# A change to a kernel

A Trainium2 kernel in raw Bass. Each change is traced through the code before it is run; then its result is given, and at the end why.

## The inputs

From the reference program:

~~~python
D_MODEL = 2048
BATCH = 1
SEQ = 256
DEPTH = 2
N_MIXERS = 2
FOX_HEADS = 16
FOX_HEAD_DIM = D_MODEL // FOX_HEADS
RET_HEADS = 8
RET_QK_DIM = D_MODEL // RET_HEADS
RET_V_DIM = 2 * RET_QK_DIM
D_FF = 4 * D_MODEL
Q_BLOCK = 128
RET_CHUNK = 128
RMS_EPS = 1e-6
ROPE_BASE = 10000.0
N_FOX = (DEPTH + 1) // 2
N_RET = DEPTH // 2
kernel_name = "fox_retnet_hybrid_trunk"
_drawn_inputs = setup_inputs
def setup_inputs(seed: int = 0) -> dict:
    key = jax.random.key(seed)
    ks = jax.random.split(key, 24)
    D = D_MODEL
    def w(k, shape, fan_in):
        return jax.random.normal(k, shape, jnp.float32) * (fan_in ** -0.5)
    def gain(k, shape):
        return 1.0 + 0.05 * jax.random.normal(k, shape, jnp.float32)
    fd = FOX_HEADS * FOX_HEAD_DIM
    rk = RET_HEADS * RET_QK_DIM
    rv = RET_HEADS * RET_V_DIM
    return {
        "x": jax.random.normal(ks[0], (BATCH, SEQ, D), jnp.float32),
        "fox_norm": gain(ks[1], (N_FOX, D)),
        "fox_wq": w(ks[2], (N_FOX, D, fd), D),
        "fox_wk": w(ks[3], (N_FOX, D, fd), D),
        "fox_wv": w(ks[4], (N_FOX, D, fd), D),
        "fox_wf": w(ks[5], (N_FOX, D, FOX_HEADS), D),
        "fox_bf": jax.random.uniform(ks[6], (N_FOX, FOX_HEADS), jnp.float32, 1.0, 5.0),
        "fox_wo": w(ks[7], (N_FOX, fd, D), fd),
        "ret_norm": gain(ks[8], (N_RET, D)),
        "ret_wq": w(ks[9], (N_RET, D, rk), D),
        "ret_wk": w(ks[10], (N_RET, D, rk), D),
        "ret_wv": w(ks[11], (N_RET, D, rv), D),
        "ret_wg": w(ks[12], (N_RET, D, rv), D),
        "ret_gn": gain(ks[13], (N_RET, rv)),
        "ret_wo": w(ks[14], (N_RET, rv, D), rv),
        "mlp_norm": gain(ks[15], (DEPTH, D)),
        "mlp_up": w(ks[16], (DEPTH, D, D_FF), D),
        "mlp_down": w(ks[17], (DEPTH, D_FF, D), D_FF),
        "final_norm": gain(ks[18], (D,)),
    }
def setup_inputs(seed=0):
    import zlib
    import numpy as np
    out = dict(_drawn_inputs(seed))
    spreads = {}
    factors = {'ret_gn': 3.155}
    for name, (base, spread) in spreads.items():
        noise = np.random.default_rng([zlib.crc32(name.encode()), seed]).standard_normal(out[name].shape)
        drawn = base * np.exp(spread * noise) if base else spread * noise
        out[name] = __import__('jax').numpy.asarray(drawn.astype(out[name].dtype))
    for name, factor in factors.items():
        out[name] = (out[name] * factor).astype(out[name].dtype)
    return out
~~~

## The kernel

This version passes the check below. Parts that the changes do not touch are left out, as marked.

~~~python
from contextlib import ExitStack
import concourse.bass as bass
from concourse import mybir
from concourse.alu_op_type import AluOpType as ALU
F32 = mybir.dt.float32
F32R = mybir.dt.float32r
ACT = mybir.ActivationFunctionType
AX_X = mybir.AxisListType.X
P = 128
D = 2048
S = 256
TOKS = S // P
NB = 512
KT = D // P
PER_SLOT = 2
SLOTS = KT // PER_SLOT
SW = PER_SLOT * NB
RAW = 4
QUADS = D // NB
FOX_HEADS, FOX_DIM = 16, 128
HPG = NB // FOX_DIM
GROUPS = FOX_HEADS // HPG
RET_HEADS, RET_QK, RET_V = 8, 256, 512
RET_HALF = RET_HEADS // 2
D_FF = 8192
SUPER = D_FF // D
EPS = 1e-6
MASKED = -3e38
# ... lines 29 to 34 stand in the diff
C_COS = C_MASK + 3 * P
# ... lines 36 to 40 left out
class Tally:
    def __init__(self, *names):
        self.base = dict.fromkeys(names, 0)
        self.off = dict.fromkeys(names, 0)
    def __call__(self, name, more=0):
        base, off = self.base[name], self.off[name] + more
        return off if isinstance(base, int) and base == 0 else base + off
    def up(self, name, by=1):
        self.off[name] += by
    def loop(self, eng, n, body, **per_round):
        before, start = dict(self.base), dict(self.off)
        with eng.Fori(0, n) as i:
            for k, d in per_round.items():
                self.base[k] = i * d + before[k]
            body(i)
        moved = {k: self.off[k] - start[k] for k in self.off if self.off[k] != start[k]}
        assert moved == per_round, (moved, per_round)
        for k, d in per_round.items():
            self.base[k] = before[k]
            self.off[k] = start[k] + n * d
def build_trunk(nc, x, w_stream, gain_t, gains, gn, wf, bf, consts, decay, out):
    with ExitStack() as ctx:
        def sb(name, cols, dt=F32, parts=P):
            return ctx.enter_context(nc.sbuf_tensor(name, [parts, cols], dt))
        def sem(name):
            return ctx.enter_context(nc.semaphore(name))
# ... lines 67 to 74 stand in the diff
        gain = sb("gain", D)
        gain_cols = sb("gain_cols", KT)
        stage = [sb(f"stage{t}", NB) for t in range(TOKS)]
        evac = [sb(f"evac{t}", NB) for t in range(TOKS)]
        wf_split = sb("wf_split", max(WF_COLS + P - 2 * FOX_HEADS, 6 * P), F32R)
# ... lines 80 to 88 left out
        at = [0]
# ... lines 90 to 95 left out
        inv_ms = cols(TOKS)
# ... lines 97 to 115 left out
        gate_rows = scratch[0:2 * FOX_HEADS, 4352:4352 + S]
# ... lines 117 to 123 stand in the diff
        decay_t = cut(3456, 384)
# ... lines 125 to 130 stand in the diff
        tr = [bank(f"tr{t}") for t in range(TOKS)]
        sc = [bank(f"sc{b}") for b in range(2)]
        mix = [bank(f"mix{b}") for b in range(2)]
        raw_in = [sem(f"raw_in{r}") for r in range(RAW)]
        hi_made = sem("hi_made")
        lo_made = sem("lo_made")
        w_used = sem("w_used")
        acc_done = pair("acc_done")
        acc_out = pair("acc_out")
        staged = pair("staged")
        tr_done = pair("tr_done")
        tr_hi = pair("tr_hi")
        tr_out = pair("tr_out")
# ... lines 144 to 151 left out
        squared = sem("squared")
# ... lines 153 to 165 left out
        inner_made = sem("inner_made")
        v_hi_made = pair("v_hi_made")
        mixed = sem("mixed")
        gsq, gmean_made, groot_made, grstd_made = (sem(n) for n in (
# ... lines 170 to 175 stand in the diff
            if not (isinstance(value, int) and value <= 0):
                eng.wait_ge(s, value)
# ... lines 178 to 218 left out
        def _(pool):
            pool.memset(wf_split[:, WF_COLS:].bitcast(F32), 0.0).then_inc(zeros_set, 1)
# ... lines 221 to 227 stand in the diff
                for t in range(TOKS):
                    wait(pool, staged[t], last_use[n])
                pool.dma_start(gain[:, :], gains[n]).then_inc(gain_in, 16)
            pool.wait_ge(lo_made, SLOTS)
# ... lines 232 to 239 stand in the diff
                pool.dma_start(decay_t, decay[bass.ds(T("head"), 1)].rearrange("o p n -> (o p) n")
                               ).then_inc(table_in, 16)
                pool.dma_start(gn_t, gn[bass.ds(T("head"), 1)].rearrange("o p n -> (o p) n")
# ... lines 243 to 287 stand in the diff
                wait(pe, tr_out[tok], T(f"tr{tok}"))
                for j in range(NB // P):
                    m = pe.transpose(tr[tok][:, j * P:(j + 1) * P], stage[tok][:, j * P:(j + 1) * P], ident)
                m.then_inc(tr_done[tok], 1)
                T.up(f"tr{tok}")
            def run_block(lhs, mid0=None, mid1=None, fresh=False):
                product(lhs, 0, 0, 5, fresh)
                if mid0:
                    mid0()
                product(lhs, 0, 5, 8)
                product(lhs, 1, 0, 4, fresh)
# ... lines 299 to 306 stand in the diff
                pe.wait_ge(x0_in[n] if tok == 0 else x1_in, 16)
                wait(pe, tr_out[n % 2], T(f"tr{n % 2}"))
# ... lines 309 to 317 left out
            def forget_gate():
                pe.wait_ge(wf_made, 1)
                pe.wait_ge(zeros_set, 2)
# ... lines 321 to 330 stand in the diff
                rows = 2 * FOX_HEADS
# ... lines 332 to 359 left out
            def transpose_probs(j):
                b = mix[j % 2]
                pe.wait_ge(probs_made, T("group") * HPG + (j + 1))
                if j >= 2:
                    pe.wait_ge(pT_out, T("group") * HPG + (j - 1))
                for part in range(3):
# ... lines 366 to 372 stand in the diff
                    v_cols = slice(j * FOX_DIM, (j + 1) * FOX_DIM)
                    o = tr[tok][:, j * P:(j + 1) * P]
# ... lines 375 to 389 left out
            def v_block():
# ... lines 391 to 407 left out
                T.up("group")
# ... lines 409 to 415 stand in the diff
            batch_of_x(1, 0)
# ... lines 417 to 423 left out
            product(xT, 0, 4, 8, fresh="by quads")
            product(xT, 1, 4, 7, fresh="by quads")
# ... lines 426 to 432 stand in the diff
                turn_gate()
            def group_and_k(i):
                run_block(xT, k_pending, q_own_and_cum)
                v_block()
                run_block(xT, mix_pending, k_own)
# ... lines 438 to 468 stand in the diff
                    pe.wait_ge(tr_out[t], T(f"tr{t}"))
                q = [qkT[:, dd * S:(dd + 1) * S] for dd in range(2)]
# ... lines 471 to 476 left out
                T.up("ret_head")
# ... lines 478 to 484 stand in the diff
                    pe.matmul(mix[t][:, :], inner_hi[:, c], v_lo[v_t], start=False, stop=False)
# ... lines 486 to 492 left out
            def ret_head(i):
                ret_v_and_gate(i)
# ... lines 495 to 540 stand in the diff
                act.activation(evac[tok][:, :], h[:, bass.ds(quad * NB + tok * D, NB)], ACT.Square,
                               accum_out=sumsq[:, bass.ds(quad + tok * QUADS, 1)]).then_inc(squared, 1)
# ... lines 543 to 549 left out
            def x_hi(tok, n):
                T.up(f"tr{n % 2}")
# ... lines 552 to 559 stand in the diff
            x_hi(0, 1)
# ... lines 561 to 586 left out
            def proj(scale, dst):
                acc_to(0, stage[0][:, :], ACT.Copy, factor(0, scale))
                split(0, 2)
                batch_qk(0, dst)
# ... lines 591 to 597 stand in the diff
                b, p = 2 * (j % 2), probs[j % 2]
# ... lines 599 to 605 left out
            def q_and_v(g):
# ... lines 607 to 615 left out
                probs_T(2)
# ... lines 617 to 629 stand in the diff
            act.wait_ge(norm_made, 1)
            proj(rstd, kT)
            act.wait_ge(gate_zed, 1)
# ... lines 633 to 687 stand in the diff
                    act.wait_ge(norm_made, 4)
                    for n in range(QUADS // 2, QUADS):
                        c = y[:, D + n * NB:D + (n + 1) * NB]
                        act.activation(c, c, ACT.Copy, scale=rstd_tok[:, 1:2]).then_inc(scaled_act, 1)
# ... lines 692 to 697 left out
            def ret_head(i):
# ... lines 699 to 701 left out
# ... lines 702 to 718 stand in the diff
                act.wait_ge(gmean_made, T("ret_head", 1))
# ... lines 720 to 739 stand in the diff
                dve.wait_ge(dve_step, T("step"))
            def split(first, last, block0=False):
                for s in range(first, last):
                    dve.wait_ge(hi_made, s + 1 if block0 else T("block") * SLOTS + (SLOTS + s + 1))
# ... lines 744 to 754 stand in the diff
                                  gain[:, bass.ds(quad * NB, NB)], ALU.mult).then_inc(staged[tok], 1)
# ... lines 756 to 770 left out
            def x_lo(tok, n):
                T.up(f"hi{n % 2}")
# ... lines 773 to 781 stand in the diff
# ... lines 782 to 813 left out
            def normalised(j):
# ... lines 815 to 818 left out
                dve.tensor_scalar(p[:, P:3 * P], p[:, P:3 * P], row_inv[:, b + 1:b + 2], None,
                                  ALU.mult).then_inc(probs_made, 1)
            def k_part(middle=None):
                split(0, 5)
# ... lines 823 to 829 stand in the diff
            def log_sigmoid():
# ... lines 831 to 837 left out
                for t in range(TOKS):
                    f_cols = slice(t * FOX_HEADS, (t + 1) * FOX_HEADS)
# ... lines 840 to 845 left out
            def q_and_v(g):
# ... lines 847 to 858 left out
                dve.scalar_tensor_tensor(negc[low, 0:P], sc[0][low, P:2 * P], -1.0, negc[low, 0:P].bitcast(F32),
# ... lines 860 to 866 stand in the diff
# ... lines 867 to 870 left out
# ... lines 871 to 881 stand in the diff
            k_part(gate_rows_out)
            log_sigmoid()
# ... lines 884 to 893 stand in the diff
                else:
                    ins = dve.scalar_tensor_tensor(h_cols, acc[tok][:, :], scale[:, tok:tok + 1], h_cols,
                                                   ALU.mult, ALU.add)
                ins.then_inc(acc_out[tok], 1)
# ... lines 898 to 957 stand in the diff
# ... lines 958 to 965 left out
            def gated_out(tok):
                dve.wait_ge(gated[tok], T("ret_head", 1))
                dve.scalar_tensor_tensor(stage[tok][:, :], mix[tok][:, :], grstd[:, tok:tok + 1], gate_r[tok],
                                         ALU.mult, ALU.mult).then_inc(staged[tok], 1)
            def ret_head(i):
                rotated(0)
# ... lines 972 to 978 stand in the diff
                                             ALU.mult, ALU.subtract).then_inc(acc_out[tok], 1)
# ... lines 980 to 985 left out
                dve.tensor_tensor(inner_lo, inner, inner_hi.bitcast(F32), ALU.subtract).then_inc(inner_made, 1)
# ... lines 987 to 1008 stand in the diff
                c = slice(t * D + n * NB, t * D + (n + 1) * NB)
                return dve.tensor_tensor(y[:, c], h[:, c], gain[:, n * NB:(n + 1) * NB], ALU.mult)
# ... lines 1011 to 1023 stand in the diff
                dve.tensor_scalar(mean_eps_tok[:, col], mean_tok[:, col], 1.0 / D, EPS, ALU.mult,
                                  ALU.add).then_inc(mean_made, 1)
                dve.wait_ge(root_made, T("mixer_norm", 1 + t))
# ... lines 1027 to 1031 left out
def weight_stream(fox_wk, fox_wq, fox_wv, fox_wo, ret_wq, ret_wk, ret_wv, ret_wg, ret_wo, mlp_up, mlp_down):
    import numpy as np
    stream = np.empty((BLOCKS, SLOTS, P, PER_SLOT, NB), np.float32)
    count = 0
    def put(*parts):
        nonlocal count
        at = 0
        for w in parts:
            n = w.shape[1]
# ... lines 1041 to 1050 stand in the diff
        for w in (fox_wk, fox_wq, fox_wv):
# ... lines 1052 to 1117 left out
    ins = [nc.dram_tensor(f"in_{n}", v.shape, F32, kind="ExternalInput").ap() for n, v in arrays.items()]
# ... lines 1119 to 1122 left out
~~~

## The check

Each version is built for the chip and then run in the instruction-level simulator with its race detector on. The run must end, and the outputs must be finite and agree with the reference within bounds. A version can fail by a data race, a semaphore race, a deadlock, NaN or inf, wrong values, a read of memory that it has not written, or a refusal by the build. The simulator fills memory that was never written with NaN and refuses most reads of bytes that still belong to an earlier tile.

## Change 1, to the kernel above

~~~diff
--- before.py
+++ after.py
@@ -29,6 +29,8 @@
 FOX_BLOCKS = GROUPS * 3 + QUADS
 MLP_BLOCKS = SUPER * 2 * QUADS
 RET_BLOCKS = 2 * (RET_HALF * 3 + QUADS)
+UPS = NB // P
+MLP_ACC = SUPER * QUADS * 3
 WF_COLS = KT * 2 * FOX_HEADS
 BLOCKS = FOX_BLOCKS + RET_BLOCKS + 2 * MLP_BLOCKS
 C_ID, C_TRI, C_ONE, C_MASK = 0, P, 2 * P, 3 * P
@@ -67,8 +69,7 @@
         def pair(name):
             return [sem(f"{name}{t}") for t in range(TOKS)]
         h = sb("h", TOKS * D)
-        xT_hi, xT_lo = sb("xT_hi", TOKS * D, F32R), sb("xT_lo", TOKS * D, F32R)
-        aT_hi, aT_lo = sb("aT_hi", TOKS * D, F32R), sb("aT_lo", TOKS * D, F32R)
+        xT, aT = sb("xT", 2 * TOKS * D, F32R), sb("aT", 2 * TOKS * D, F32R)
         raw = sb("raw", RAW * SW)
         w_hi, w_lo = sb("w_hi", SLOTS * SW, F32R), sb("w_lo", SLOTS * SW, F32R)
         const = sb("const", C_END)
@@ -117,7 +118,8 @@
         log_f = sb("log_f", TOKS * FOX_HEADS)
         bias_f = cut(3840 + 32 * 6, FOX_HEADS)
         qkT = cut(0, 4 * S)
-        v_hi, v_lo = ([part[:, (t + 1) * D - NB:(t + 1) * D] for t in range(TOKS)] for part in (aT_hi, aT_lo))
+        v_hi, v_lo = ([aT[:, (KT - NB // P) * 2 * S + (c * TOKS + t) * NB:][:, 0:NB] for t in range(TOKS)]
+                      for c in range(2))
         gate_r = [cut(2048 + t * NB, NB) for t in range(TOKS)]
         inner = cut(3072, 384)
         inner_hi, inner_lo = wf_split[:, 0:3 * P], wf_split[:, 3 * P:6 * P]
@@ -125,6 +127,14 @@
         gn_t = cut(3840, RET_V)
         rot = cut(4352, 4 * S)
         y = raw
+        def piece(buf, kt, part, tok=None):
+            start = (2 * kt + part) * S
+            return buf[:, start:start + S] if tok is None else buf[:, start + tok * P:start + (tok + 1) * P]
+        def quad_of(buf, quad, part, tok):
+            view = buf[:, :].rearrange("p (k c s) -> p k c s", k=KT, c=2)
+            return view[:, bass.ds(quad * (NB // P), NB // P), part, tok * P:(tok + 1) * P]
+        def by_kt(tile):
+            return tile[:, :].rearrange("p (k s) -> p k s", k=NB // P)
         def bank(name):
             return ctx.enter_context(nc.psum_tensor(name, [P, NB], F32))
         acc = [bank(f"acc{t}") for t in range(TOKS)]
@@ -170,6 +180,7 @@
             "gsq", "gmean_made", "groot_made", "grstd_made"))
         gated = pair("gated")
         scaled_dve, scaled_act = sem("scaled_dve"), sem("scaled_act")
+        low_out, up_squared, up_hi, up_made = (sem(n) for n in ("low_out", "up_squared", "up_hi", "up_made"))
         stored = sem("stored")
         block = ctx.enter_context(nc.Block())
         def wait(eng, s, value):
@@ -221,7 +232,7 @@
             pool.memset(log_f_group[:, :], 0.0).then_inc(zeros_set, 1)
             pool.dma_start(bias_f, bf).then_inc(bias_in, 16)
             fox_staged = QUADS
-            mlp_staged = SUPER * QUADS + QUADS
+            mlp_staged = QUADS
             ret_staged = RET_HEADS * 2 + QUADS
             last_use = [0, fox_staged, fox_staged + mlp_staged, fox_staged + mlp_staged + ret_staged]
             def load_gain(n):
@@ -232,8 +243,8 @@
             load_gain(0)
             load_gain(1)
             load_gain(2)
-            T = Tally("head", "block")
-            T.up("block", FOX_BLOCKS + MLP_BLOCKS)
+            T = Tally("head", "acc")
+            T.up("acc", FOX_BLOCKS + MLP_ACC)
             def head(i):
                 wait(pool, inner_made, T("head"))
                 wait(pool, gated[1], T("head"))
@@ -243,45 +254,48 @@
                                ).then_inc(table_in, 16)
                 pool.wait_ge(table_in, T("head") * 32 + 32)
                 for t in range(TOKS):
-                    pool.wait_ge(acc_out[t], T("block") + 3)
+                    pool.wait_ge(acc_out[t], T("acc") + 3)
                     pool.tensor_tensor(gate_r[t], gate_r[t], gn_t, ALU.mult).then_inc(gated[t], 1)
                 T.up("head")
-                T.up("block", 3)
+                T.up("acc", 3)
             head(0)
-            T.loop(pool, RET_HALF - 1, head, head=1, block=3)
-            T.up("block", QUADS)
-            T.loop(pool, RET_HALF, head, head=1, block=3)
+            T.loop(pool, RET_HALF - 1, head, head=1, acc=3)
+            T.up("acc", QUADS)
+            T.loop(pool, RET_HALF, head, head=1, acc=3)
             load_gain(3)
         @block.tensor
         def _(pe):
-            T = Tally("block", "tr0", "tr1", "staged0", "staged1", "group", "ret_head")
+            T = Tally("block", "acc", "up", "tr0", "tr1", "staged0", "staged1", "group", "ret_head")
+            def next_block():
+                T.up("block")
+                T.up("acc")
             def product(lhs, tok, first, last, fresh=False):
-                hi_t, lo_t = lhs
                 for s in range(first, last):
                     if s == 0:
-                        wait(pe, acc_out[tok], T("block"))
+                        wait(pe, acc_out[tok], T("acc"))
                         if fresh is True:
                             pe.wait_ge(tr_out[tok], T(f"tr{tok}"))
                     if fresh == "by quads" and s * PER_SLOT % (NB // P) == 0:
                         n = s * PER_SLOT // (NB // P)
                         pe.wait_ge(tr_out[n % 2], (tok * QUADS + n) // 2 + 1)
+                    if fresh == "by ups":
+                        pe.wait_ge(up_made, T("up") - KT + (s + 1) * PER_SLOT)
                     if tok == 0:
                         pe.wait_ge(lo_made, T("block") * SLOTS + (s + 1))
                     for kk in range(PER_SLOT):
                         kt = s * PER_SLOT + kk
-                        x_cols = slice(tok * D + kt * P, tok * D + (kt + 1) * P)
+                        hi, lo = piece(lhs, kt, 0, tok), piece(lhs, kt, 1, tok)
                         w_cols = slot_cols(s, kk)
-                        pe.matmul(acc[tok][:, :], hi_t[:, x_cols], w_hi[:, w_cols], start=(kt == 0), stop=False)
-                        pe.matmul(acc[tok][:, :], hi_t[:, x_cols], w_lo[:, w_cols], start=False, stop=False)
-                        m = pe.matmul(acc[tok][:, :], lo_t[:, x_cols], w_hi[:, w_cols], start=False,
-                                      stop=(kt == KT - 1))
+                        pe.matmul(acc[tok][:, :], hi, w_hi[:, w_cols], start=(kt == 0), stop=False)
+                        pe.matmul(acc[tok][:, :], hi, w_lo[:, w_cols], start=False, stop=False)
+                        m = pe.matmul(acc[tok][:, :], lo, w_hi[:, w_cols], start=False, stop=(kt == KT - 1))
                     if s == SLOTS - 1:
                         m.then_inc(acc_done[tok], 1)
                     elif tok == TOKS - 1:
                         m.then_inc(w_used, 1)
             def batch(tok, by_act=False, blocks_ago=0):
                 if by_act:
-                    pe.wait_ge(acc_out[tok], T("block", 1 - blocks_ago))
+                    pe.wait_ge(acc_out[tok], T("acc", 1 - blocks_ago))
                 else:
                     T.up(f"staged{tok}")
                     pe.wait_ge(staged[tok], T(f"staged{tok}"))
@@ -299,8 +313,33 @@
                 if mid1:
                     mid1()
                 product(lhs, 1, 4, 8)
+                next_block()
+            def up_block(first=None):
+                for j in range(UPS):
+                    bank = acc[j % 2]
+                    for s in (2 * j, 2 * j + 1):
+                        if s == 2 * j:
+                            wait(pe, acc_out[j % 2], T("acc", j // 2))
+                        pe.wait_ge(lo_made, T("block") * SLOTS + (s + 1))
+                        if first and s == 1:
+                            first()
+                        for kk in range(KT // 2):
+                            kt = s % 2 * (KT // 2) + kk
+                            if first and s == 1 and kt == KT - NB // P:
+                                for t in range(TOKS):
+                                    pe.wait_ge(tr_out[t], T(f"tr{t}"))
+                            w_cols = slice(s * SW + kk * P, s * SW + (kk + 1) * P)
+                            both = xT[:, 2 * kt * S:2 * (kt + 1) * S]
+                            pe.matmul(bank[:, :], w_hi[:, w_cols], both, start=(kt == 0), stop=False)
+                            m = pe.matmul(bank[:, 0:S], w_lo[:, w_cols], piece(xT, kt, 0), start=False,
+                                          stop=(kt == KT - 1))
+                        if s % 2:
+                            m.then_inc(acc_done[j % 2], 1)
+                        else:
+                            m.then_inc(w_used, 1)
                 T.up("block")
-            xT, aT = (xT_hi, xT_lo), (aT_hi, aT_lo)
+                T.up("acc", 2)
+                T.up("up", UPS)
             pending = lambda: batch(1)
             own = lambda: batch(0)
             def batch_of_x(tok, n):
@@ -321,10 +360,9 @@
                 z = sc[1][:, 0:S]
                 for kt in range(KT):
                     f_cols = slice(kt * 2 * FOX_HEADS, kt * 2 * FOX_HEADS + P)
-                    for x_t in (xT_hi, xT_lo):
-                        x_both = x_t[:, :].rearrange("p (t d) -> p t d", t=TOKS)[:, :, kt * P:(kt + 1) * P]
-                        m = pe.matmul(z, wf_split[:, f_cols], x_both, start=(kt == 0 and x_t is xT_hi),
-                                      stop=(kt == KT - 1 and x_t is xT_lo))
+                    for part in range(2):
+                        m = pe.matmul(z, wf_split[:, f_cols], piece(xT, kt, part), start=(kt == 0 and part == 0),
+                                      stop=(kt == KT - 1 and part == 1))
                 m.then_inc(gate_done, 1)
             def turn_gate():
                 pe.wait_ge(gate_out, 1)
@@ -366,7 +404,7 @@
                     m = pe.transpose(b[:, part * P:(part + 1) * P], probs[j % 2][:, part * P:(part + 1) * P], ident)
                 m.then_inc(pT_done, 1)
             def mix_values(tok, blocks_ago):
-                pe.wait_ge(acc_out[tok], T("block", 1 - blocks_ago))
+                pe.wait_ge(acc_out[tok], T("acc", 1 - blocks_ago))
                 pe.wait_ge(pT_out, T("group") * HPG)
                 wait(pe, tr_out[tok], T(f"tr{tok}"))
                 for j in range(HPG):
@@ -409,7 +447,7 @@
                 product(xT, 1, 5, 7)
                 mix_values(0, 0)
                 product(xT, 1, 7, 8)
-                T.up("block")
+                next_block()
             def mix_pending():
                 mix_values(1, 1)
             product(xT, 0, 0, 3, fresh="by quads")
@@ -426,7 +464,7 @@
             forget_gate()
             k_own()
             product(xT, 1, 7, 8, fresh="by quads")
-            T.up("block")
+            next_block()
             pe.wait_ge(const_in, 16)
             def k_pending_and_gate():
                 k_pending()
@@ -438,31 +476,29 @@
             run_block(xT, k_pending_and_gate, q_own_and_cum)
             v_block()
             run_block(xT, mix_pending, k_own)
-            T.loop(pe, GROUPS - 2, group_and_k, block=3, tr0=3, tr1=3, group=1)
+            T.loop(pe, GROUPS - 2, group_and_k, block=3, acc=3, tr0=3, tr1=3, group=1)
             run_block(xT, k_pending, q_own_and_cum)
             v_block()
             run_block(aT, mix_pending, own, fresh=True)
             T.loop(pe, QUADS - 1, lambda i: run_block(aT, pending, own),
-                   block=1, tr0=1, tr1=1, staged0=1, staged1=1)
+                   block=1, acc=1, tr0=1, tr1=1, staged0=1, staged1=1)
             def mlp(last):
-                run_block(xT, pending, own, fresh=True)
-                def ups(i):
-                    T.loop(pe, QUADS - 1, lambda i: run_block(xT, pending, own),
-                           block=1, tr0=1, tr1=1, staged0=1, staged1=1)
+                up_block(first=pending)
+                def ups(n):
+                    T.loop(pe, n, lambda i: up_block(), block=1, acc=2, up=UPS)
                 def chunk(i):
-                    ups(i)
-                    run_block(aT, pending, fresh=True)
-                    T.loop(pe, QUADS - 1, lambda i: run_block(aT), block=1)
-                    run_block(xT, None, own)
-                T.loop(pe, SUPER - 1, chunk, block=2 * QUADS, tr0=QUADS, tr1=QUADS, staged0=QUADS, staged1=QUADS)
-                ups(None)
+                    run_block(aT, fresh="by ups")
+                    T.loop(pe, QUADS - 1, lambda i: run_block(aT), block=1, acc=1)
+                    ups(QUADS)
+                ups(QUADS - 1)
+                T.loop(pe, SUPER - 1, chunk, block=2 * QUADS, acc=3 * QUADS, up=KT)
                 if last:
-                    run_block(aT, pending, fresh=True)
-                    T.loop(pe, QUADS - 1, lambda i: run_block(aT), block=1)
+                    run_block(aT, fresh="by ups")
+                    T.loop(pe, QUADS - 1, lambda i: run_block(aT), block=1, acc=1)
                 else:
-                    run_block(aT, pending, own, fresh=True)
+                    run_block(aT, None, own, fresh="by ups")
                     T.loop(pe, QUADS - 1, lambda i: run_block(aT, pending, own),
-                           block=1, tr0=1, tr1=1, staged0=1, staged1=1)
+                           block=1, acc=1, tr0=1, tr1=1, staged0=1, staged1=1)
             mlp(last=False)
             def ret_scores():
                 for t in range(TOKS):
@@ -478,7 +514,7 @@
             def ret_mix():
                 pe.wait_ge(inner_made, T("ret_head"))
                 for t in range(TOKS):
-                    pe.wait_ge(acc_out[t], T("block"))
+                    pe.wait_ge(acc_out[t], T("acc"))
                 def mix_one(t, part, v_t, first, last):
                     c = slice(part * P, (part + 1) * P)
                     pe.matmul(mix[t][:, :], inner_hi[:, c], v_hi[v_t], start=first, stop=False)
@@ -495,46 +531,53 @@
                 run_block(xT, pending, own)
             def ret_half(first_pending, last):
                 run_block(xT, first_pending, own, fresh=(first_pending is pending))
-                T.loop(pe, RET_HALF - 1, ret_head, block=3, tr0=2, tr1=2, staged0=2, staged1=2, ret_head=1)
+                T.loop(pe, RET_HALF - 1, ret_head, block=3, acc=3, tr0=2, tr1=2, staged0=2, staged1=2, ret_head=1)
                 ret_v_and_gate(None)
                 if last:
                     run_block(aT, pending, own, fresh=True)
                     T.loop(pe, QUADS - 1, lambda i: run_block(aT, pending, own),
-                           block=1, tr0=1, tr1=1, staged0=1, staged1=1)
+                           block=1, acc=1, tr0=1, tr1=1, staged0=1, staged1=1)
                 else:
                     run_block(aT, pending, fresh=True)
-                    T.loop(pe, QUADS - 1, lambda i: run_block(aT), block=1)
+                    T.loop(pe, QUADS - 1, lambda i: run_block(aT), block=1, acc=1)
             ret_half(pending, last=False)
             ret_half(None, last=True)
             mlp(last=True)
         @block.scalar
         def _(act):
-            T = Tally("block", "tr0", "tr1", "squared", "group", "ret_head", "norm")
-            def split(first, last, block0=False):
+            T = Tally("block", "acc", "used", "up", "tr0", "tr1", "squared", "group", "ret_head", "norm")
+            def next_block():
+                T.up("block")
+                T.up("acc")
+                T.up("used", SLOTS - 1)
+            def split(first, last, block0=False, ups=False):
                 for s in range(first, last):
                     use = s // RAW + 1
                     if block0:
                         act.wait_ge(raw_in[s % RAW], 16 * use)
                     else:
                         act.wait_ge(raw_in[s % RAW], T("block") * (16 * SLOTS // RAW) + 16 * (SLOTS // RAW + use))
-                        if s == SLOTS - 1:
-                            act.wait_ge(acc_done[1], T("block", 1))
+                        if ups and s % 2:
+                            act.wait_ge(acc_done[s // 2 % 2], T("acc", s // 4 + 1))
+                        elif ups:
+                            act.wait_ge(w_used, T("used", s // 2 + 1))
+                        elif s == SLOTS - 1:
+                            act.wait_ge(acc_done[1], T("acc", 1))
                         else:
-                            act.wait_ge(w_used, T("block") * (SLOTS - 1) + (s + 1))
+                            act.wait_ge(w_used, T("used", s + 1))
                     act.activation(w_hi[:, s * SW:(s + 1) * SW], raw[:, s % RAW * SW:(s % RAW + 1) * SW],
                                    ACT.Copy).then_inc(hi_made, 1)
             def batch_hi(tok, dst, quad):
                 T.up(f"tr{tok}")
                 act.wait_ge(tr_done[tok], T(f"tr{tok}"))
-                act.activation(dst[:, bass.ds(quad * NB + tok * D, NB)], tr[tok][:, :],
-                               ACT.Copy).then_inc(tr_hi[tok], 1)
+                act.activation(quad_of(dst, quad, 0, tok), by_kt(tr[tok]), ACT.Copy).then_inc(tr_hi[tok], 1)
             def batch_qk(tok, dst):
                 act.wait_ge(tr_done[tok], T(f"tr{tok}", 1))
                 act.activation(dst.rearrange("p (j s) -> p j s", j=4)[:, :, tok * P:(tok + 1) * P],
                                tr[tok][:, :].rearrange("p (j s) -> p j s", j=4), ACT.Copy).then_inc(tr_out[tok], 1)
                 T.up(f"tr{tok}")
             def acc_to(tok, dst, func, scale):
-                act.wait_ge(acc_done[tok], T("block", 1))
+                act.wait_ge(acc_done[tok], T("acc", 1))
                 act.activation(dst, acc[tok][:, :], func, scale=scale).then_inc(acc_out[tok], 1)
             def square(tok, quad):
                 wait(act, squared, T("squared"))
@@ -552,8 +595,7 @@
                 act.wait_ge(tr_done[n % 2], T(f"tr{n % 2}"))
                 for j in range(NB // P):
                     kt = n * (NB // P) + j
-                    c = slice(tok * D + kt * P, tok * D + (kt + 1) * P)
-                    ins = act.activation(xT_hi[:, c], tr[n % 2][:, j * P:(j + 1) * P], ACT.Copy,
+                    ins = act.activation(piece(xT, kt, 0, tok), tr[n % 2][:, j * P:(j + 1) * P], ACT.Copy,
                                          scale=gain_cols[:, kt:kt + 1])
                 ins.then_inc(tr_hi[n % 2], 1)
             x_hi(0, 0)
@@ -591,7 +633,7 @@
                 split(2, 6)
                 acc_to(1, stage[1][:, :], ACT.Copy, factor(1, scale))
                 split(6, 8)
-                T.up("block")
+                next_block()
                 batch_qk(1, dst)
             def exponentials(j):
                 act.wait_ge(score_out, T("group") * HPG + (j + 1))
@@ -617,13 +659,13 @@
                 split(1, 3)
                 probs_T(3)
                 split(3, 4)
-                batch_hi(0, aT_hi, g)
+                batch_hi(0, aT, g)
                 split(4, 7)
                 acc_to(1, v_fox[1], ACT.Copy, factor(1, rstd))
                 split(7, 8)
-                T.up("block")
+                next_block()
                 T.up("group")
-                batch_hi(1, aT_hi, g)
+                batch_hi(1, aT, g)
             def group_and_k(g):
                 q_and_v(g)
                 proj(rstd, kT)
@@ -633,55 +675,62 @@
             act.activation(gate_e, gate_a, ACT.Exp, scale=-1.0).then_inc(gate_exp, 1)
             act.wait_ge(gate_exp, 1)
             act.activation(gate_l, gate_e, ACT.Ln, bias=1.0).then_inc(gate_ln, 1)
-            T.loop(act, GROUPS - 1, group_and_k, block=3, tr0=3, tr1=3, group=1)
+            T.loop(act, GROUPS - 1, group_and_k, block=3, acc=3, used=3 * (SLOTS - 1), tr0=3, tr1=3, group=1)
             q_and_v(GROUPS - 1)
             def add_block(n, normed=False, batches=False, feeds=True):
                 if normed:
-                    act.wait_ge(acc_out[0], T("block", 1))
+                    act.wait_ge(acc_out[0], T("acc", 1))
                     square(0, n)
                 if feeds:
                     split(0, 2)
                 if batches:
-                    batch_hi(0, xT_hi, n)
+                    batch_hi(0, xT, n)
                 if feeds:
                     split(2, 7)
                 if normed:
-                    act.wait_ge(acc_out[1], T("block", 1))
+                    act.wait_ge(acc_out[1], T("acc", 1))
                     square(1, n)
                 if feeds:
                     split(7, 8)
-                T.up("block")
+                next_block()
                 if batches:
-                    batch_hi(1, xT_hi, n)
+                    batch_hi(1, xT, n)
             def adds(normed):
                 if normed:
                     T.loop(act, QUADS, lambda n: add_block(n, normed=True, batches=True),
-                           block=1, tr0=1, tr1=1, squared=2)
+                           block=1, acc=1, used=SLOTS - 1, tr0=1, tr1=1, squared=2)
                 else:
-                    T.loop(act, QUADS, add_block, block=1)
+                    T.loop(act, QUADS, add_block, block=1, acc=1, used=SLOTS - 1)
             def up_block(u):
-                acc_to(0, evac[0][:, :], ACT.Relu, 1.0)
-                split(0, 2)
-                batch_hi(0, aT_hi, u)
-                split(2, 7)
-                acc_to(1, evac[1][:, :], ACT.Relu, 1.0)
-                split(7, 8)
+                for j in range(UPS):
+                    b = j % 2
+                    split(2 * j, 2 * j + 1, ups=True)
+                    act.wait_ge(acc_done[b], T("acc", j // 2 + 1))
+                    act.activation(evac[b][:, 0:S], acc[b][:, S:2 * S], ACT.Copy).then_inc(low_out, 1)
+                    split(2 * j + 1, 2 * j + 2, ups=True)
+                    act.wait_ge(up_squared, T("up", j + 1))
+                    act.activation(aT[:, bass.ds((u * UPS + j) * 2 * S, S)], stage[b][:, S:2 * S],
+                                   ACT.Copy).then_inc(up_hi, 1)
                 T.up("block")
-                batch_hi(1, aT_hi, u)
+                T.up("acc", 2)
+                T.up("used", UPS)
+                T.up("up", UPS)
             def mlp(last):
                 def ups():
-                    T.loop(act, QUADS, up_block, block=1, tr0=1, tr1=1)
+                    T.loop(act, QUADS, up_block, block=1, acc=2, used=UPS, up=UPS)
                 def chunk(i):
                     ups()
                     adds(normed=False)
                 act.wait_ge(squared, T("squared"))
                 T.up("norm")
-                T.loop(act, SUPER - 1, chunk, block=2 * QUADS, tr0=QUADS, tr1=QUADS)
+                T.loop(act, SUPER - 1, chunk, block=2 * QUADS, acc=3 * QUADS,
+                       used=QUADS * (UPS + SLOTS - 1), up=KT)
                 ups()
                 if last:
-                    T.loop(act, QUADS - 1, lambda n: add_block(n, normed=True), block=1, squared=2)
+                    T.loop(act, QUADS - 1, lambda n: add_block(n, normed=True),
+                           block=1, acc=1, used=SLOTS - 1, squared=2)
                     for t in range(TOKS):
-                        act.wait_ge(acc_out[t], T("block", 1))
+                        act.wait_ge(acc_out[t], T("acc", 1))
                         square(t, QUADS - 1)
                         act.wait_ge(mean_made, T("norm", 1 + t))
                         act.activation(root_tok[:, t:t + 1], mean_eps_tok[:, t:t + 1], ACT.Sqrt).then_inc(root_made, 1)
@@ -702,17 +751,17 @@
                 split(2, 7)
                 acc_to(1, evac[1][:, :], ACT.Copy, factor(1, rstd))
                 split(7, 8)
-                T.up("block")
+                next_block()
                 batch_qk(1, qkT)
                 def high_v(tok):
-                    act.wait_ge(acc_done[tok], T("block", 1))
+                    act.wait_ge(acc_done[tok], T("acc", 1))
                     act.activation(v_hi[tok], acc[tok][:, :], ACT.Copy,
                                    scale=factor(tok, rstd)).then_inc(v_hi_made[tok], 1)
                 high_v(0)
                 split(0, 7)
                 high_v(1)
                 split(7, 8)
-                T.up("block")
+                next_block()
                 act.wait_ge(mixed, T("ret_head", 1))
                 for t in range(TOKS):
                     act.activation(gate_r[t], mix[t][:, :], ACT.Square, accum_out=gsum[:, t:t + 1]).then_inc(gsq, 1)
@@ -720,20 +769,23 @@
                 act.activation(groot, gmean, ACT.Sqrt).then_inc(groot_made, 1)
                 acc_to(0, gate_r[0], ACT.Silu, factor(0, rstd))
                 split(0, 2)
-                batch_hi(0, aT_hi, i)
+                batch_hi(0, aT, i)
                 split(2, 7)
                 acc_to(1, gate_r[1], ACT.Silu, factor(1, rstd))
                 split(7, 8)
-                T.up("block")
-                batch_hi(1, aT_hi, i)
+                next_block()
+                batch_hi(1, aT, i)
                 T.up("ret_head")
             for half in range(2):
-                T.loop(act, RET_HALF, ret_head, block=3, tr0=2, tr1=2, ret_head=1)
+                T.loop(act, RET_HALF, ret_head, block=3, acc=3, used=3 * (SLOTS - 1), tr0=2, tr1=2, ret_head=1)
                 adds(normed=(half == 1))
             mlp(last=True)
         @block.vector
         def _(dve):
-            T = Tally("block", "hi0", "hi1", "step", "norm", "mixer_norm", "group", "ret_head")
+            T = Tally("block", "acc", "up", "hi0", "hi1", "step", "norm", "mixer_norm", "group", "ret_head")
+            def next_block():
+                T.up("block")
+                T.up("acc")
             def step(ins):
                 ins.then_inc(dve_step, 1)
                 T.up("step")
@@ -744,11 +796,10 @@
                     c = slice(s * SW, (s + 1) * SW)
                     dve.tensor_tensor(w_lo[:, c], raw[:, s % RAW * SW:(s % RAW + 1) * SW],
                                       w_hi[:, c].bitcast(F32), ALU.subtract).then_inc(lo_made, 1)
-            def batch_lo(tok, dst_hi, dst_lo, quad):
+            def batch_lo(tok, dst, quad):
                 T.up(f"hi{tok}")
                 dve.wait_ge(tr_hi[tok], T(f"hi{tok}"))
-                c = bass.ds(quad * NB + tok * D, NB)
-                dve.tensor_tensor(dst_lo[:, c], tr[tok][:, :], dst_hi[:, c].bitcast(F32),
+                dve.tensor_tensor(quad_of(dst, quad, 1, tok), by_kt(tr[tok]), quad_of(dst, quad, 0, tok).bitcast(F32),
                                   ALU.subtract).then_inc(tr_out[tok], 1)
             def gained(tok, quad):
                 dve.tensor_tensor(stage[tok][:, :], h[:, bass.ds(quad * NB + tok * D, NB)],
@@ -773,9 +824,8 @@
                 dve.wait_ge(tr_hi[n % 2], T(f"hi{n % 2}"))
                 for j in range(NB // P):
                     kt = n * (NB // P) + j
-                    c = slice(tok * D + kt * P, tok * D + (kt + 1) * P)
-                    ins = dve.scalar_tensor_tensor(xT_lo[:, c], tr[n % 2][:, j * P:(j + 1) * P],
-                                                   gain_cols[:, kt:kt + 1], xT_hi[:, c].bitcast(F32),
+                    ins = dve.scalar_tensor_tensor(piece(xT, kt, 1, tok), tr[n % 2][:, j * P:(j + 1) * P],
+                                                   gain_cols[:, kt:kt + 1], piece(xT, kt, 0, tok).bitcast(F32),
                                                    ALU.mult, ALU.subtract)
                 ins.then_inc(tr_out[n % 2], 1)
             x_lo(0, 0)
@@ -823,7 +873,7 @@
                 if middle:
                     middle()
                 split(5, 8)
-                T.up("block")
+                next_block()
             def gate_rows_out():
                 dve.wait_ge(gate_done, 1)
                 dve.tensor_copy(gate_rows, sc[1][0:2 * FOX_HEADS, 0:S]).then_inc(gate_out, 1)
@@ -860,7 +910,7 @@
                                          ALU.mult, ALU.subtract).then_inc(cum_out, 1)
                 dve.wait_ge(cum_out, T("group", 1))
                 split(4, 8)
-                T.up("block")
+                next_block()
                 masked(0)
                 normalised(0)
                 masked(1)
@@ -871,11 +921,11 @@
                 split(0, 1)
                 normalised(3)
                 split(1, 4)
-                batch_lo(0, aT_hi, aT_lo, g)
+                batch_lo(0, aT, g)
                 split(4, 8)
-                T.up("block")
+                next_block()
                 T.up("group")
-                batch_lo(1, aT_hi, aT_lo, g)
+                batch_lo(1, aT, g)
             def group_and_k(g):
                 q_and_v(g)
                 k_part()
@@ -884,10 +934,10 @@
             dve.wait_ge(const_in, 16)
             dve.wait_ge(zeros_set, 2)
             dve.tensor_copy(pick, const[0:C_ROWS, C_PICK:C_PICK + HPG])
-            T.loop(dve, GROUPS - 1, group_and_k, block=3, hi0=1, hi1=1, step=2 * HPG + 1, group=1)
+            T.loop(dve, GROUPS - 1, group_and_k, block=3, acc=3, hi0=1, hi1=1, step=2 * HPG + 1, group=1)
             q_and_v(GROUPS - 1)
             def add(tok, n, scale):
-                dve.wait_ge(acc_done[tok], T("block", 1))
+                dve.wait_ge(acc_done[tok], T("acc", 1))
                 h_cols = h[:, bass.ds(n * NB + tok * D, NB)]
                 if scale is None:
                     ins = dve.tensor_tensor(h_cols, acc[tok][:, :], h_cols, ALU.add)
@@ -898,60 +948,64 @@
             def add_block(n, scale, batches=False, feeds=True):
                 add(0, n, scale)
                 if batches:
-                    dve.wait_ge(acc_out[0], T("block", 1))
+                    dve.wait_ge(acc_out[0], T("acc", 1))
                     gained(0, n)
                 if feeds:
                     split(0, 2)
                 if batches:
-                    batch_lo(0, xT_hi, xT_lo, n)
+                    batch_lo(0, xT, n)
                 if feeds:
                     split(2, 7)
                 add(1, n, scale)
                 if batches:
-                    dve.wait_ge(acc_out[1], T("block", 1))
+                    dve.wait_ge(acc_out[1], T("acc", 1))
                     gained(1, n)
                 if feeds:
                     split(7, 8)
-                T.up("block")
+                next_block()
                 if batches:
-                    batch_lo(1, xT_hi, xT_lo, n)
+                    batch_lo(1, xT, n)
             def adds(scale, batches):
                 if batches:
                     dve.wait_ge(gain_in, T("norm") * 16)
-                    T.loop(dve, QUADS, lambda n: add_block(n, scale, True), block=1, hi0=1, hi1=1)
+                    T.loop(dve, QUADS, lambda n: add_block(n, scale, True), block=1, acc=1, hi0=1, hi1=1)
                 else:
-                    T.loop(dve, QUADS, lambda n: add_block(n, scale), block=1)
+                    T.loop(dve, QUADS, lambda n: add_block(n, scale), block=1, acc=1)
             def up_block(u):
-                def squares(tok):
-                    dve.wait_ge(acc_out[tok], T("block", 1))
-                    dve.tensor_tensor(stage[tok][:, :], evac[tok][:, :], evac[tok][:, :],
-                                      ALU.mult).then_inc(staged[tok], 1)
-                squares(0)
-                split(0, 2)
-                batch_lo(0, aT_hi, aT_lo, u)
-                split(2, 7)
-                squares(1)
-                split(7, 8)
+                for j in range(UPS):
+                    b = j % 2
+                    total, sq = stage[b][:, 0:S], stage[b][:, S:2 * S]
+                    split(2 * j, 2 * j + 1)
+                    dve.wait_ge(low_out, T("up", j + 1))
+                    dve.tensor_tensor(total, acc[b][:, 0:S], evac[b][:, 0:S], ALU.add).then_inc(acc_out[b], 1)
+                    dve.wait_ge(acc_out[b], T("acc", j // 2 + 1))
+                    dve.scalar_tensor_tensor(sq, total, 0.0, total, ALU.max, ALU.mult).then_inc(up_squared, 1)
+                    split(2 * j + 1, 2 * j + 2)
+                    dve.wait_ge(up_hi, T("up", j + 1))
+                    at = (u * UPS + j) * 2 * S
+                    dve.tensor_tensor(aT[:, bass.ds(at + S, S)], sq, aT[:, bass.ds(at, S)].bitcast(F32),
+                                      ALU.subtract).then_inc(up_made, 1)
                 T.up("block")
-                batch_lo(1, aT_hi, aT_lo, u)
+                T.up("acc", 2)
+                T.up("up", UPS)
             def mlp(last):
                 norm_for_mlp()
                 def ups():
-                    T.loop(dve, QUADS, up_block, block=1, hi0=1, hi1=1)
+                    T.loop(dve, QUADS, up_block, block=1, acc=2, up=UPS)
                 def chunk(i):
                     ups()
                     adds(inv_ms, False)
-                T.loop(dve, SUPER - 1, chunk, block=2 * QUADS, hi0=QUADS, hi1=QUADS)
+                T.loop(dve, SUPER - 1, chunk, block=2 * QUADS, acc=3 * QUADS, up=KT)
                 ups()
                 if last:
-                    T.loop(dve, QUADS - 1, lambda n: add_block(n, inv_ms), block=1)
+                    T.loop(dve, QUADS - 1, lambda n: add_block(n, inv_ms), block=1, acc=1)
                 else:
                     adds(inv_ms, True)
             adds(None, True)
             mlp(last=False)
             norm_for_mixer()
             def rotated(tok):
-                dve.wait_ge(acc_out[tok], T("block", 1))
+                dve.wait_ge(acc_out[tok], T("acc", 1))
                 e = evac[tok][:, :].rearrange("p (m f d) -> p m f d", m=2, f=2)
                 o = stage[tok][:, :].rearrange("p (m f d) -> p m f d", m=2, f=2)
                 r = [rot[:, k * S:(k + 1) * S].rearrange("p (m d) -> p m d", m=2) for k in range(4)]
@@ -972,7 +1026,7 @@
                 split(0, 7)
                 rotated(1)
                 split(7, 8)
-                T.up("block")
+                next_block()
                 def low_v(tok):
                     dve.wait_ge(v_hi_made[tok], T("ret_head", 1))
                     dve.scalar_tensor_tensor(v_lo[tok], acc[tok][:, :], rstd[:, tok:tok + 1], v_hi[tok].bitcast(F32),
@@ -987,22 +1041,22 @@
                 split(4, 7)
                 low_v(1)
                 split(7, 8)
-                T.up("block")
+                next_block()
                 dve.wait_ge(gsq, T("ret_head") * TOKS + TOKS)
                 dve.tensor_scalar(gmean, gsum, 1.0 / RET_V, EPS, ALU.mult, ALU.add).then_inc(gmean_made, 1)
                 dve.wait_ge(groot_made, T("ret_head", 1))
                 step(dve.reciprocal(grstd, groot))
                 gated_out(0)
                 split(0, 2)
-                batch_lo(0, aT_hi, aT_lo, i)
+                batch_lo(0, aT, i)
                 split(2, 7)
                 gated_out(1)
                 split(7, 8)
-                T.up("block")
-                batch_lo(1, aT_hi, aT_lo, i)
+                next_block()
+                batch_lo(1, aT, i)
                 T.up("ret_head")
             for half in range(2):
-                T.loop(dve, RET_HALF, ret_head, block=3, hi0=1, hi1=1, step=5, ret_head=1)
+                T.loop(dve, RET_HALF, ret_head, block=3, acc=3, hi0=1, hi1=1, step=5, ret_head=1)
                 adds(None, half == 1)
             mlp(last=True)
             def final_gain(t, n):
@@ -1011,13 +1065,13 @@
             dve.wait_ge(gain_in, 16 * 4)
             dve.wait_ge(lo_made, BLOCKS * SLOTS)
             for t in range(TOKS):
-                dve.wait_ge(acc_out[t], T("block"))
+                dve.wait_ge(acc_out[t], T("acc"))
                 for n in range(QUADS - 1):
                     final_gain(t, n)
             for t in range(TOKS):
                 col = slice(t, t + 1)
                 add(t, QUADS - 1, inv_ms)
-                dve.wait_ge(acc_out[t], T("block", 1))
+                dve.wait_ge(acc_out[t], T("acc", 1))
                 step(final_gain(t, QUADS - 1))
                 dve.wait_ge(squared, T("norm") * TOKS * QUADS + TOKS * (QUADS - 1) + 1 + t)
                 step(dve.tensor_reduce(mean_tok[:, col], sumsq[:, t * QUADS:(t + 1) * QUADS], AX_X, ALU.add))
@@ -1041,10 +1095,14 @@
             stream[count, :, :, :, at:at + n] = w.reshape(SLOTS, PER_SLOT, P, n).transpose(0, 2, 1, 3)
             at += n
         count += 1
+    def put_up(w):
+        nonlocal count
+        stream[count].reshape(UPS, 2, P, KT // 2, P)[...] = w.reshape(2, KT // 2, P, UPS, P).transpose(3, 0, 2, 1, 4)
+        count += 1
     def mlp(up, down):
         for c in range(SUPER):
             for u in range(QUADS):
-                put(up[:, c * D + u * NB:c * D + (u + 1) * NB])
+                put_up(up[:, c * D + u * NB:c * D + (u + 1) * NB])
             for n in range(QUADS):
                 put(down[c * D:(c + 1) * D, n * NB:(n + 1) * NB])
     for g in range(GROUPS):
~~~

### Trace

1. The hunks in order.
   - Constants: UPS = 4, MLP_ACC = 4·4·3 = 48.
   - xT and aT become single interleaved buffers; per kt there are 256 hi columns, then 256 lo columns.
   - v_hi and v_lo move inside aT. New helpers are `piece`, `quad_of`, `by_kt`.
   - New semaphores: low_out, up_squared, up_hi, up_made.
   - Pool: mlp_staged drops to QUADS, and acc_out waits use a new count "acc".
   - PE: `product` gets `fresh == "by ups"`; a new `up_block` uses weights as stationary data and writes acc[0], acc[1]; `forget_gate` is re-indexed; the MLP loops are rebuilt.
   - Scalar: `split` gets `ups`, a "used" count tracks w_used, and `up_block` writes evac and the hi half of aT.
   - Vector: `up_block` writes stage and the lo half of aT.
   - Host: `put_up` reorders the up weights.

2. Layout. `piece(aT, kt, part)` starts at (2kt+part)·256. The new v tiles start at 12·512 = 6144 and the last ends at 6144 + 3·512 + 512 = 8192, the buffer end. That range is kt 12 to 15, quad 3, written by `batch_hi(..., aT, 3)` only after that head's mix. Total columns are 2·2·2048 = 8192 per buffer, the same as before. `quad_of` views k, c, s as 16·2·256 = 8192. Closed.

3. Host order. A w of [2048, 512] reshaped to (2, 8, 128, 4, 128) and transposed by (3, 0, 2, 1, 4) gives (j, half, p, kk, column), which is slot 2j+half. PE reads slot s = 2j+half, columns kk·128, for kt = half·8+kk. They agree.

4. Does the up product compute the right sum? `both` is 512 columns, hi then lo, so the bank gets w_hi·x_hi in 0:256 and w_hi·x_lo in 256:512. Then w_lo·x_hi is added to 0:256. Only kt = 0 has start, on the whole-bank matmul, so the 0:S matmul accumulates where bits are set, as the Trainium skill's PSUM page describes for flags 0. Scalar copies 256:512, Vector adds 0:256, and `max(total,0)*total` is the squared ReLU. Correct.

5. Could the two readers meet in one bank? Scalar reads acc[b] and increments low_out; Vector waits `low_out, T("up", j + 1)` before reading acc[b]. PE rewrites after acc_out: for j = 2 it waits acc+1, which Vector's j = 0 add provides. Ordered.

6. Does Vector's wait on low_out before `split(2j+1)` starve PE? The splits produce the next block's slots (`T("block") * SLOTS + (SLOTS + s + 1)`), so the current block's eight slots already exist. Scalar's slot-reuse waits: s = 1 needs acc_done[0] ≥ acc+1, s = 3 acc_done[1] ≥ acc+1, s = 5 acc_done[0] ≥ acc+2, s = 7 acc_done[1] ≥ acc+2; even s needs w_used ≥ used + s/2 + 1. PE gives four w_used per up block and seven per ordinary block, matching `used`. No cycle appears.

7. First up block. PE runs s = 0 over kt 0 to 7; quads 0 and 1 were covered because the last mixer block's `pending` and `own` wait for the earlier tr_out. At s = 1 `first()` transposes quad 3 of token tile 1 after waiting for quad 2, and at kt = 12 PE waits on both tr_out. Vector first writes stage[0] only after acc_done[0], later than that transpose of stage[1]. Closed.

8. Stage and evac reuse. stage[b] is rewritten at j+2, after Vector has waited up_hi for j+1, so Scalar's read is finished. evac[b] is rewritten at j+2 only after acc_done of a bank that waited acc_out, hence after Vector's add. Closed.

9. Does each down block wait for every aT piece it reads? The calls are `run_block(aT, fresh="by ups")`. Its body is unchanged: `product(lhs, 0, 0, 5, fresh)`, then `product(lhs, 0, 5, 8)`, then `product(lhs, 1, 0, 4, fresh)`. The second call carries no fresh. After the first four ups, T("up") = 16: slots 0 to 4 of token tile 0 wait up_made ≥ 2, 4, 6, 8, 10, covering kt 0 to 9. Slots 5, 6, 7 read kt 10 to 15 with no up_made wait.

10. Do other waits cover them? At s = 0 PE waits `acc_out[0], T("acc")`, with T("acc") eight past the MLP start. Its last increment comes from u = 3, j = 2, feature tile kt 14, and Vector issues that after the up_made subtraction of kt 13. So kt 10 to 13 are behind that wait in Vector's program. For kt 14 there is lo_made: PE at s = 6 waits for slot 6 of the down block, which Vector makes in `split(6, 7)` of j = 3, after the kt 14 subtraction.

11. For kt 15, Vector's order at u = 3, j = 3 is `split(6, 7)`, the low_out wait, acc_out[1], up_squared, `split(7, 8)`, the up_hi wait at 16, then the subtraction into aT columns 15·512+256 onward with up_made. The slot 7 lo_made therefore fires before the subtraction of kt 15. Scalar likewise emits hi_made for slot 7 before it waits up_squared and writes columns 15·512 onward. PE at token tile 0, s = 7 has only waited that lo_made, acc_out[0] from kt 14, and up_made ≥ 10. It reads `piece(aT, 15, 0, 0)` and `piece(aT, 15, 1, 0)`.

12. Is there a further link? mid0 is absent at all these calls (`None` in the non-last branch), acc_out[1] is waited only when token tile 1 starts, and its up_made waits at s = 0 to 3 reach at most 8. Even token tile 1 never waits for 16. The old `fresh is True` waited tr_out at s = 0, covering all of aT; the new form spreads the wait over slots and loses it for the last ones. The engines synchronise only through semaphores, as the Trainium skill's architecture page says, so Scalar's and Vector's kt 15 writes are unordered against PE's reads.

13. Remaining counts. MLP acc is 4·(8+4) = 48 = MLP_ACC; the chunk loop's acc = 12, used = 4·(4+7) = 44 and up = 16 match. The gate sums hi and lo pieces as before. Nothing earlier fails.

14. Forecast: the first down block leaves its token-tile-0 matmuls on kt 15 unordered with the writes of that piece, on every schedule and in every chunk. If timing happened to favour PE's wait, the values might be right, yet the race detector should report the missing order. A data race is expected.

Verdict before the run: it fails with a data race (chance of passing: 8 in 100).

### Result

The version failed with a data race.

~~~text
RaceCondition: Single-core race (core 0)
READ(aT) without proper synchronization with prior op WRITE(aT) which is Activation instruction #356, but this READ is only synchronized with Activation instructions through #355.
Prior Instruction I-6835 : ACT Activation out=[dt.float32r@aT_set:R[Activation_tmp_6833][[8192, 128], [1, 256]]] in=[dt.float32@stage1_set+256:[[512, 128], [1, 256]], 0, 1, 0] func=ActivationFunctionType.Copy  update:S[up_hi]++1
Current Instruction I-2329 :  PE Matmult out=[dt.float32@acc0_set:[[512, 128], [1, 512]]] in=[dt.float32r@w_hi_set+7680:[[8192, 128], [1, 512]], dt.float32r@aT_set+7680:[[8192, 128], [1, 128]]] start_tensor_calc=False stop_tensor_calc=False tile_size=(128, 128) tile_position=(0, 0) 
~~~

## Trying a fix

Steps 9 to 12 found this fault. READ(aT) at aT_set+7680 is `piece(aT, 15, 0, 0)`, beside w_hi_set+7680, slot 7. I-6835 is Scalar's Copy from stage1_set+256, which updates up_hi; `product(lhs, 0, 5, 8)` drops `fresh`, so PE never waits for it.

~~~diff
--- before.py
+++ after.py
@@ -309,5 +309,5 @@
                 if mid0:
                     mid0()
-                product(lhs, 0, 5, 8)
+                product(lhs, 0, 5, 8, fresh)
                 product(lhs, 1, 0, 4, fresh)
                 if mid1:
~~~

Slots 5, 6 and 7 of token tile 0 now wait for up_made 12, 14 and 16 in each chunk. The last follows both writes of kt 15, since Vector waits up_hi before its subtraction. Those writes need only up-block results and slots already fed, so no cycle forms. With `fresh` True only s = 0 acts, so other callers are unchanged. No count moves; a fault hidden behind this one, perhaps in a left-out line, is the remaining risk. Chance of passing: 86 in 100.

The patched version passed the check.

The run confirms that passing `fresh` on clears the check, in simulation only; it was not run on a chip. The patch cures the fault, giving up only the overlap of slot 7's matmuls with kt 15's last writes. Slots 5 and 6 were already covered. Token tile 1's `up_made` waits were redundant even before the patch, since token tile 0 has by then waited for a higher value of the same count.

"so PE never waits for it" is too strong: later down blocks are ordered after kt 15 through `acc_out[0]`. "12, 14 and 16 in each chunk" fits the first; each later chunk adds 16.

## Why change 1 failed

The deciding rule, from the Trainium skill's architecture overview, is that engines synchronise only through semaphores and unsynchronised access is a real hazard. A `lo_made` wait for a weight slot orders nothing that Vector does after making that slot.

Before the change, `fresh is True` waited on `tr_out[tok]` at s = 0, which covered the token tile's whole share of aT. A chip can read stale kt 15 data; how often is not run.

The trace in hindsight. The forecast was right, and by the real cause; steps 9 to 11 decided it, and the patched version passes once the missing call carries the flag.

Step 9 is false in a side remark, "Its body is unchanged": the three quoted calls are, but `run_block` now ends in `next_block()` instead of `T.up("block")`. The finding does not depend on it. Step 2's order of the retention mix and `batch_hi` leaned partly on left-out lines; the patched version keeps that layout and passes, which settles it for the simulator only.

To carry over. When one wait on a whole buffer is replaced by a wait per slot, list every call that consumes the slots, check that each passes the flag or comes after another wait that covers the pieces it reads, and compare the largest value awaited before the last piece is read with that piece's increment.
